# Final norm and output of the last token group reworked around transposed tiles, with the first norm's placement shifted

A Trainium2 kernel in Tile, reviewed for correctness before it was run.

## The reference

~~~python
import jax, jax.numpy as jnp
from jax import lax
import numpy as np
D_MODEL = 1024
BATCH = 1
SEQ = 1024
DEPTH = 1
D_MIX = D_MODEL
D_POOL = D_MIX // 2
D_LRU = D_MIX - D_POOL
POOL_WINDOWS = (2, 4, 8, 16)
N_POOL_GROUPS = len(POOL_WINDOWS)
POOL_GROUP_WIDTH = D_POOL // N_POOL_GROUPS
LRU_HEADS = 8
LRU_BLOCK = D_LRU // LRU_HEADS
CONV_WIDTH = 4
LRU_C = 8.0
D_FF = 4 * D_MODEL
PLE_DIM = 256
RMS_EPS = 1e-6
D_IN_PROJ = D_POOL + D_LRU + D_LRU
kernel_name = "hybrid_pool_rglru_block"
def rms_norm(x, g):
    xf = x.astype(jnp.float32)
    y = xf * lax.rsqrt(jnp.mean(xf * xf, axis=-1, keepdims=True) + RMS_EPS)
    return (y * g.astype(jnp.float32)).astype(x.dtype)
def multiscale_pool_mixer(u, pool_w, pool_b, pool_scale):
    B, S, _ = u.shape
    ug = u.reshape(B, S, N_POOL_GROUPS, POOL_GROUP_WIDTH).astype(jnp.float32)
    csum = jnp.cumsum(ug, axis=1)
    t = jnp.arange(S)
    outs = []
    for g, w in enumerate(POOL_WINDOWS):
        c = csum[:, :, g]
        c_lag = jnp.pad(c, ((0, 0), (w, 0), (0, 0)))[:, :S]
        count = jnp.minimum(t + 1, w).astype(jnp.float32)
        outs.append((c - c_lag) / count[None, :, None] - ug[:, :, g])
    d = jnp.stack(outs, axis=2).astype(u.dtype)
    y = jnp.einsum('bsgc,gcd->bsgd', d, pool_w) + pool_b
    return y.reshape(B, S, D_POOL) * pool_scale
def causal_depthwise_conv(u, w, b):
    S = u.shape[1]
    upad = jnp.pad(u, ((0, 0), (CONV_WIDTH - 1, 0), (0, 0)))
    y = b
    for k in range(CONV_WIDTH):
        y = y + upad[:, k:k + S] * w[k]
    return y
def _linear_recurrence_combine(c1, c2):
    a1, b1 = c1
    a2, b2 = c2
    return a1 * a2, a2 * b1 + b2
def rg_lru(u, gate_a_w, gate_a_b, gate_x_w, gate_x_b, lru_L):
    B, S, W = u.shape
    uh = u.reshape(B, S, LRU_HEADS, LRU_BLOCK)
    r = jax.nn.sigmoid(jnp.einsum('bshi,hij->bshj', uh, gate_a_w) + gate_a_b).reshape(B, S, W)
    i = jax.nn.sigmoid(jnp.einsum('bshi,hij->bshj', uh, gate_x_w) + gate_x_b).reshape(B, S, W)
    log_a = LRU_C * r.astype(jnp.float32) * jax.nn.log_sigmoid(lru_L.astype(jnp.float32))
    a = jnp.exp(log_a)
    mult = jnp.sqrt(-jnp.expm1(2.0 * log_a))
    is_first = (jnp.arange(S) == 0)[None, :, None]
    mult = jnp.where(is_first, 1.0, mult)
    b = mult * (i * u).astype(jnp.float32)
    _, h = lax.associative_scan(_linear_recurrence_combine, (a, b), axis=1)
    return h.astype(u.dtype)
def setup_inputs(seed: int = 0) -> dict:
    key = jax.random.key(seed)
    ks = jax.random.split(key, 24)
    f32 = jnp.float32
    nrm = lambda k, shape, scale: jax.random.normal(k, shape, f32) * scale
    gain = lambda k, shape: 1.0 + 0.05 * jax.random.normal(k, shape, f32)
    L = DEPTH
    rad = jnp.sqrt(jax.random.uniform(ks[12], (L, D_LRU), f32, 0.9 ** 2, 0.999 ** 2))
    lru_L = jnp.log(rad) - jnp.log1p(-rad)
    return {
        "x": jax.random.normal(ks[0], (BATCH, SEQ, D_MODEL), f32),
        "p": jax.random.normal(ks[1], (DEPTH, BATCH, SEQ, PLE_DIM), f32),
        "norm_mix_g": gain(ks[2], (L, D_MODEL)),
        "w_in": nrm(ks[3], (L, D_MODEL, D_IN_PROJ), D_MODEL ** -0.5),
        "pool_w": nrm(ks[4], (L, N_POOL_GROUPS, POOL_GROUP_WIDTH, POOL_GROUP_WIDTH), POOL_GROUP_WIDTH ** -0.5),
        "pool_b": nrm(ks[5], (L, N_POOL_GROUPS, POOL_GROUP_WIDTH), 0.01),
        "pool_scale": gain(ks[6], (L, D_POOL)),
        "conv_w": nrm(ks[7], (L, CONV_WIDTH, D_LRU), CONV_WIDTH ** -0.5),
        "conv_b": nrm(ks[8], (L, D_LRU), 0.01),
        "gate_a_w": nrm(ks[9], (L, LRU_HEADS, LRU_BLOCK, LRU_BLOCK), LRU_BLOCK ** -0.5),
        "gate_a_b": nrm(ks[10], (L, LRU_HEADS, LRU_BLOCK), 0.01),
        "gate_x_w": nrm(ks[11], (L, LRU_HEADS, LRU_BLOCK, LRU_BLOCK), LRU_BLOCK ** -0.5),
        "gate_x_b": nrm(ks[13], (L, LRU_HEADS, LRU_BLOCK), 0.01),
        "lru_L": lru_L,
        "w_out": nrm(ks[14], (L, D_MIX, D_MODEL), D_MIX ** -0.5),
        "norm_mlp_g": gain(ks[15], (L, D_MODEL)),
        "w_up": nrm(ks[16], (L, D_MODEL, D_FF), D_MODEL ** -0.5),
        "w_down": nrm(ks[17], (L, D_FF, D_MODEL), D_FF ** -0.5),
        "norm_ple_g": gain(ks[18], (L, D_MODEL)),
        "w_ple_gate": nrm(ks[19], (L, D_MODEL, D_MODEL), D_MODEL ** -0.5),
        "b_ple_gate": nrm(ks[20], (L, D_MODEL), 0.01),
        "w_ple_proj": nrm(ks[21], (L, PLE_DIM, D_MODEL), PLE_DIM ** -0.5),
        "norm_final_g": gain(ks[22], (D_MODEL,)),
    }
def reference(x, p, norm_mix_g, w_in, pool_w, pool_b, pool_scale, conv_w, conv_b,
              gate_a_w, gate_a_b, gate_x_w, gate_x_b, lru_L, w_out, norm_mlp_g,
              w_up, w_down, norm_ple_g, w_ple_gate, b_ple_gate, w_ple_proj, norm_final_g):
    h = x
    for l in range(DEPTH):
        z = rms_norm(h, norm_mix_g[l])
        proj = z @ w_in[l]
        u_pool = proj[..., :D_POOL]
        u_lru = proj[..., D_POOL:D_POOL + D_LRU]
        u_gate = proj[..., D_POOL + D_LRU:]
        y_pool = multiscale_pool_mixer(u_pool, pool_w[l], pool_b[l], pool_scale[l])
        xb = causal_depthwise_conv(u_lru, conv_w[l], conv_b[l])
        y_lru = rg_lru(xb, gate_a_w[l], gate_a_b[l], gate_x_w[l], gate_x_b[l], lru_L[l])
        y_lru = y_lru * jax.nn.gelu(u_gate)
        h = h + jnp.concatenate([y_pool, y_lru], axis=-1) @ w_out[l]
        z = rms_norm(h, norm_mlp_g[l])
        h = h + jnp.square(jax.nn.relu(z @ w_up[l])) @ w_down[l]
        z = rms_norm(h, norm_ple_g[l])
        gate = jax.nn.sigmoid(z @ w_ple_gate[l] + b_ple_gate[l])
        h = h + gate * (p[l] @ w_ple_proj[l])
    return rms_norm(h, norm_final_g)
_drawn_inputs = setup_inputs
def setup_inputs(seed=0):
    import zlib
    import numpy as np
    out = dict(_drawn_inputs(seed))
    spreads = {}
    factors = {'pool_b': 8.0,
     'conv_b': 6.399,
     'gate_a_b': 64.0,
     'gate_x_b': 64.0,
     'norm_ple_g': 23.814,
     'b_ple_gate': 200.0}
    for name, (base, spread) in spreads.items():
        noise = np.random.default_rng([zlib.crc32(name.encode()), seed]).standard_normal(out[name].shape)
        drawn = base * np.exp(spread * noise) if base else spread * noise
        out[name] = __import__('jax').numpy.asarray(drawn.astype(out[name].dtype))
    for name, factor in factors.items():
        out[name] = (out[name] * factor).astype(out[name].dtype)
    return out
~~~

## The kernel before

This version passed the check below.

Parts that the change does not touch are left out, as marked.

~~~python
from contextlib import ExitStack
import concourse.bass as bass
import concourse.tile as tile
from concourse import mybir
from concourse._compat import with_exitstack
F32 = mybir.dt.float32
F32R = mybir.dt.float32r
BF16 = mybir.dt.bfloat16
AF = mybir.ActivationFunctionType
ALU = mybir.AluOpType
P = 128
S = 1024
D = 1024
DFF = 4096
HALF = 512
EPS = 1e-6
WARM = 9
URGENT = 200
SOON = 20
AFTER = (), (), (0,), (1,), (2, 3), (4, 5), (6,)
AHEAD = ((0,), (1, 2), (3,), ())
IN = {("P5", 2): (0, 1), ("P5", 3): (2, 3), ("P3", 0): (4, 5), ("P3", 1): (6, 7)}
LATER = ((), (0, 1), (2, 3), (4, 5), (6, 7), (), ())
GROUPS = (slice(0, 512), slice(512, 1024), slice(512, 768), slice(768, 1024))
NT = D // P
ORDER = ((0, 1, 2, 3, 4, 5, 6, 7), (2, 3, 4, 5), (6, 7, 0, 1), (6, 7, 0, 1))
DONE = ((), (0, 1, 2, 3), (4, 5), (6, 7))
LAST = ((0, 1, 2, 3), (4, 5, 6, 7), (), ())
FETCH = ((0, 1, 2, 3), (), (0, 1), ())
NLRU = 4
NPOOL = 4
WINDOWS = (2, 4, 8, 16)
TAPS = 4
CHUNK = 16
NCHUNK = DFF // P // CHUNK
NPAIR = DFF // P // 2
PLE = 256
COLS = {}
# ... lines 39 to 45 left out
NVEC = _n
# ... lines 47 to 63 left out
):
    nc = tc.nc
    pool = ctx.enter_context(tc.tile_pool(name="pool", bufs=1))
    wp = ctx.enter_context(tc.tile_pool(name="wp", bufs=2))
    pp = ctx.enter_context(tc.tile_pool(name="pp", bufs=2, space=bass.MemoryType.PSUM))
    pd = ctx.enter_context(tc.tile_pool(name="pd", bufs=4, space=bass.MemoryType.PSUM))
    def fixed(name, dt):
        return pool.tile([P, S], dt, name=name)
    h_all = pool.tile([P, NT, S], F32, name="h")
    H = [h_all[:, i] for i in range(NT)]
    t_all = pool.tile([P, 6, S], F32, name="t")
    T = [t_all[:, i] for i in range(6)]
    recip_t = pool.tile([P, 16], F32, name="recip_t")
    a_all = pool.tile([P, 2 * NT * S + 64], F32R, name="a")
    def a_pair(i, n=0):
        return tuple(a_all[:, (2 * i + x) * S + n : (2 * i + x + 1) * S + n] for x in range(2))
    A = [a_pair(i) for i in range(NT)]
    spaces = {}
    def space(name, n, dt, side="left"):
        spaces[name] = ExitStack()
        sb = spaces[name].enter_context(tc.tile_pool(name=name, bufs=1, side=side))
        return [sb.tile([P, S], dt, name=f"{name}{i}") for i in range(n)]
# ... lines 86 to 89 left out
    R = fixed("rstd", F32)
    dram = ctx.enter_context(tc.tile_pool(name="act", bufs=1, space=bass.MemoryType.DRAM))
    ACT = [
        [
            [dram.tile([P, 2, 2, HALF], F32, name=f"act{c}_{g}_{tp}") for tp in range(CHUNK // 4)]
# ... lines 95 to 98 left out
    edge = ctx.enter_context(tc.tile_pool(name="edge", bufs=1, side="right"))
    spread = edge.tile([P, 72], F32, name="edge")
    B = pairs(space("y", 12, F32R)) + pairs(space("y2", 4, F32R, "right"))
    def bank(name):
        return pd.tile([P, HALF], F32, tag="pd", name=name)
    def banks(name):
        return pp.tile([P, S], F32, tag="pp", name=name)
    HALVES = FIRST, SECOND = slice(0, HALF), slice(HALF, S)
# ... lines 107 to 109 left out
    turn = []
    def psum(name, one=False):
        turn.append(name)
        if one or len(turn) % 2 == 1:
# ... lines 114 to 117 left out
    def turns(z):
        return z.rearrange("p (a j) -> p j a", a=2)
    def got(ps):
        if ps.shape[-1] > HALF:
            return ps.rearrange("p (b j a) -> p b a j", b=2, a=2)
        return ps.rearrange("p (j a) -> p a j", a=2)
    def by(x, ps):
        if ps.shape[-1] > HALF:
            return x.rearrange("p (b a j) -> p b a j", b=2, a=2)
        return x.rearrange("p (a j) -> p a j", a=2)
    def col(name, i):
        c = COLS[name] + i
        return vecs[:, c : c + 1]
    in_order = [True]
    def pin(ins):
        return tc.keep_in_program_order(ins) if in_order else ins
    lowest = []
    def split(src, hi, lo, g=None, eng=None):
        if g is None:
            first = pin(nc.scalar.activation(hi, src, AF.Copy))
# ... lines 138 to 142 left out
    def raw_tile(name):
        return wp.tile([P, S], F32, tag="raw", name=f"{name}_raw")
    def weight_tiles(name):
        return [wp.tile([P, S], F32R, tag=f"w{x}", name=f"{name}_{x}") for x in ("hi", "lo")]
    newest = []
    def load_weights(src, name, width=S, eng=None, queue=nc.sync, offset=0):
        raw = raw_tile(name)[:, :width]
        hi, lo = (t[:, :width] for t in weight_tiles(name))
# ... lines 151 to 176 left out
    def up_step(m, step):
# ... lines 178 to 208 left out
        if step == 1:
# ... lines 210 to 212 left out
            return w
        w = split_weights(name, b if step == 2 else s1)
        up_lower[m, step] = lowest[0]
        return w
    W, X, S2, early = {}, [], [], []
    KINDS = [(c, kind) for c in range(NCHUNK) for kind in ("P1", "P2", "P4", "P6", "P7", "P5", "P3")]
    PLACE = {"P1": (0, 0), "P7": (0, 1), "P2": (1, 0), "P3": (1, 1), "P4": (2, 0), "P5": (2, 1), "P6": (3, 0)}
    NOPS = len(KINDS)
    NQ = NT // 2
    def load_w(c, ij, q):
        if c < NCHUNK:
            nc.sync.dma_start(W[ij, q], w_down[c, ij, q])
    def load_x(n, tp):
        if n < NOPS:
            c, kind = KINDS[n]
            g, y = PLACE[kind]
            return nc.sync.dma_start(X[tp].rearrange("p (t s) -> p t s", t=2), ACT[c][g][tp][:, :, y])
    def down_step(c, kind, q):
        name = f"wd{c}_{kind}_{q}"
        w11, w12, w21, w22 = (W[ij, q] for ij in range(4))
        src, ij = {
            "P1": (w11, None), "P2": (w12, None), "P6": (S2[q] if S2 else None, None), "P7": (w21, 2),
            "P4": (w22, None), "P5": (w11, 0), "P3": (w12, 1),
        }[kind]
        hi, lo = early.pop() if early else weight_tiles(name)
        with tc.high_priority(SOON):
            split(src, hi, lo)
        if kind == "P4":
            dv(ALU.subtract, w21, w11, w21)
# ... lines 242 to 245 left out
        elif kind == "P7":
            dv(ALU.add, w11, S2[q], w11)
        if ij is not None:
            load_w(c + 1, ij, q)
        return hi, lo
# ... lines 251 to 253 left out
    ]
    todo += [(load_weights, w_in[i], f"wi{i}", S, None, nc.sync, URGENT * (i > 2)) for i in range(9)]
    todo += [(load_weights, w_out[o], f"wo{o}", S, None, nc.sync, URGENT * (o == 0)) for o in range(NT)]
    todo += [(up_step, m, step) for m in range(NPAIR) for step in range(4)]
    todo += [(down_step, c, kind, q) for c, kind in KINDS for q in range(NQ)]
    for g, os in enumerate(FETCH):
        todo += [(load_weights, w_gate[o], f"wg{g}_{o}") for o in os]
    todo.reverse()
    asked = []
# ... lines 263 to 266 left out
    def weights():
        ask()
        return asked.pop(0)
    def mm(parts, whi, wlo, zhi, zlo, first, last, only=None, more=False, held=False):
        outs = [
            (slice(hs.start + n, hs.start + min(n + HALF, w)), ps[:, n : min(n + HALF, w)])
            for hs, ps in parts
            for w in (hs.stop - hs.start,)
            for n in range(0, w, HALF)
            if only is None or hs.start + n == only.start
        ]
        for w, z in ((whi, zhi), (whi, zlo), (wlo, zhi)):
            for hs, ps in outs:
                ins = nc.tensor.matmul(
                    ps, w, turns(z[:, hs]),
                    start=first and z is zhi and w is whi,
                    stop=last and w is wlo,
                    skip_group_check=more,
                )
                if held:
                    tc.keep_in_program_order(ins)
                    held = False
    def kblk(t, k):
        return t[:, k * P : (k + 1) * P]
    vecs = pool.tile([P, NVEC], F32, name="vecs")
    nc.scalar.dma_start(vecs, vec)
    heat = pool.tile([P, P], BF16, name="heat")
    tc.keep_in_program_order(nc.vector.memset(heat, 1.0))
    nc.vector.memset(T[4][:, :P], 1.0)
    ones = pool.tile([P, P], F32R, name="ones")
    nc.vector.tensor_copy(ones, T[4][:, :P])
    ones_f = f32(ones)
    eps = pool.tile([P, 1], F32, name="eps")
    nc.scalar.activation(eps, ones_f[:, :1], AF.Copy, scale=EPS)
    class Norm:
        def __init__(self, name, acc, tmp, eng=None):
            self.name, self.acc, self.tmp = name, acc, tmp
            self.eng = eng or nc.vector
            self.n = {}
        def add(self, t, hs=slice(0, S)):
            n = self.n.get(hs.start, 0)
            if n == 0:
                pin(nc.scalar.activation(self.acc[:, hs], t[:, hs], AF.Square))
            else:
                sq = self.tmp[n % len(self.tmp)][:, hs]
                pin(nc.scalar.activation(sq, t[:, hs], AF.Square))
                self.eng.tensor_tensor(self.acc[:, hs], self.acc[:, hs], sq, ALU.add)
            self.n[hs.start] = n + 1
        def parts(self, hs):
            n = hs.stop - hs.start
            j = (hs.start // HALF) % 2
            return hl(2 * j)[:, :n], hl(2 * j + 1)[:, :n]
        def casts(self, halves=HALVES):
            for hs in halves:
                hi, lo = self.parts(hs)
                nc.scalar.activation(hi, self.acc[:, hs], AF.Copy)
                ins = nc.vector.tensor_tensor(lo, self.acc[:, hs], f32(hi), ALU.subtract)
                tc.keep_in_program_order(ins)
        def sums(self, halves=HALVES, cast=False):
            parts = []
            for hs in halves:
                hi, lo = self.parts(hs)
                o = bank(f"{self.name}_ps{hs.start}")[:, : hs.stop - hs.start]
                in_order[:] = [True] * cast
                if not cast:
                    nc.vector.tensor_copy(hi, self.acc[:, hs])
                    nc.vector.tensor_tensor(lo, self.acc[:, hs], f32(hi), ALU.subtract)
                pin(nc.tensor.matmul(o, ones, hi, start=True, stop=False))
                pin(nc.tensor.matmul(o, ones, lo, start=False, stop=True))
                in_order.clear()
                parts.append((hs, o))
            return parts
        def sums_of(self, hs, squares):
            o = bank(f"{self.name}_ps{hs.start}")[:, : hs.stop - hs.start]
            for n, sq in enumerate(squares):
                nc.tensor.matmul(o, ones_f, sq, start=n == 0, stop=n == len(squares) - 1)
            return [(hs, o)]
        def rstd(self, out, parts=None):
            for hs, o in parts or self.sums():
                r = out[:, hs]
                nc.vector.transpose(r, o)
                r = r.rearrange("p (b t) -> p b t", t=32)
                n = r.shape[1]
                few = spread[:, 16 * (hs.start // HALF) :][:, :n]
                nc.scalar.activation(few, r[:, :, 0], AF.Sqrt, bias=eps, scale=1.0 / D)
                nc.vector.reciprocal(few, few)
                nc.vector.transpose(r, few.unsqueeze(2).broadcast_to([P, n, 32]))
    def tables():
        one = ones_f[:, :16]
        tc.keep_in_program_order(
            nc.vector.tensor_tensor_scan(recip_t, one, one, 0.0, ALU.mult, ALU.add)
        )
        nc.vector.reciprocal(recip_t, recip_t)
        nc.sync.dma_start(T[5][:, FIRST], gates)
        nc.sync.dma_start(T[5][:, SECOND], pool_w)
    sp = pool.tile([P, 8, NLRU], F32, name="sp")
    neg, e, s, s2, poly, cpos, cneg, pool_bs = (sp[:, i] for i in range(8))
    def softplus():
        c0 = COLS["lru_l"]
        lv = vecs[:, c0 : c0 + NLRU]
        with tc.issue_after(lowest[0]):
            nc.vector.tensor_scalar_mul(neg, lv, -1.0)
        nc.vector.tensor_tensor(e, lv, neg, ALU.max)
        nc.scalar.activation(e, e, AF.Exp, scale=-1.0)
        nc.vector.tensor_scalar_add(s, e, 2.0)
        nc.vector.reciprocal(s, s)
        nc.vector.tensor_tensor(s, s, e, ALU.mult)
        nc.vector.tensor_tensor(s2, s, s, ALU.mult)
        nc.vector.memset(poly, 1.0 / 19)
        for n in range(8, -1, -1):
            nc.vector.tensor_tensor(poly, poly, s2, ALU.mult)
            nc.vector.tensor_scalar_add(poly, poly, 1.0 / (2 * n + 1))
        nc.vector.tensor_tensor(poly, poly, s, ALU.mult)
        nc.vector.tensor_scalar(neg, neg, 0.0, 8.0, ALU.max, ALU.mult)
        nc.vector.scalar_tensor_tensor(cpos, poly, 16.0, neg, ALU.mult, ALU.add)
        nc.vector.tensor_scalar_mul(cneg, cpos, -1.0)
        c_b, c_s = COLS["pool_b"], COLS["pool_s"]
        with tc.issue_after(lowest[0]):
            nc.vector.tensor_tensor(pool_bs, vecs[:, c_b : c_b + NPOOL], vecs[:, c_s : c_s + NPOOL], ALU.mult)
    norm = Norm("n0", T[0], T[1:3])
    ps_l = [psum(f"ps_l{o}") for o in range(3)]
    wide = heat.unsqueeze(1).broadcast_to([P, HALF // P, P])
    for _ in range(WARM):
        nc.tensor.matmul(ps_l[2][0][1][:, :HALF], heat, wide, start=True, stop=True)
    for k in range(NT):
        halves = HALVES if k < 2 else (slice(0, S),)
        if k == 1:
            whi, wlo = weights()
        for hs in halves:
            nc.sync.dma_start(H[k][:, hs], xT[k * P : (k + 1) * P, hs])
            if k == hs.start == 0:
                raw = raw_tile("wl0")[:, : 3 * P]
                whi, wlo = (t[:, : 3 * P] for t in weight_tiles("wl0"))
                nc.sync.dma_start(raw, w_lru[:P, :])
                pin(nc.vector.tensor_copy(whi, raw))
            split(H[k][:, hs], A[k][0][:, hs], A[k][1][:, hs], col("g_mix", k))
            if k > 1:
                whi, wlo = weights()
            if k == hs.start == 0:
                pin(nc.vector.tensor_tensor(wlo, raw, f32(whi), ALU.subtract))
        for i in AFTER[k] if k < len(AFTER) else (k,):
            norm.add(H[i])
        if k == NT - 1:
            in_order.clear()
            ask()
        if k == 2:
            softplus()
        if k == 3:
            tables()
        if k == NT - 1:
            norm.rstd(R)
        if k < 2:
            for hs in HALVES:
                for o in range(3):
                    mm(ps_l[o], kblk(whi, o), kblk(wlo, o), *A[k], k == 0, False, hs)
            continue
        for o in range(3):
            mm(ps_l[o], kblk(whi, o), kblk(wlo, o), *A[k], False, k == NT - 1)
    def project(i):
        whi, wlo = weights()
        ps = psum(f"ps_i{i}")
        for k in range(NT):
            mm(ps, kblk(whi, k), kblk(wlo, k), *A[k], k == 0, k == NT - 1)
        return ps
    def normed(dst, parts):
        for hs, ps in parts:
            nc.vector.tensor_tensor(by(dst[:, hs], ps), got(ps), by(R[:, hs], ps), ALU.mult)
    def conv(o, ps):
        u, xb = (H[6], T[4])[o % 2], H[o]
        normed(u, ps)
        nc.scalar.activation(
            xb, u, AF.Identity, bias=col("conv_b", o), scale=col("conv_w", 4 * o + TAPS - 1)
        )
        for j in range(1, TAPS):
            nc.vector.scalar_tensor_tensor(
                xb[:, j:], u[:, : S - j], col("conv_w", 4 * o + TAPS - 1 - j), xb[:, j:],
                ALU.mult, ALU.add,
            )
        split(xb, *B[4 + o])
    GATED = T[5], T[1], T[0], T[1]
    LSETS = ((H[4], H[5], H[6]), (H[7], T[3], T[4]))
    HEADS = slice(0, 64), slice(64, P)
    def ask_small():
        split(T[5], *small)
    def lru_gates(o):
# ... lines 452 to 455 left out
        halves = [
            [(hs.start + n, x[:, n : n + HALF]) for hs, x in parts for n in range(0, hs.stop - hs.start, HALF)]
            for parts in ps
        ]
        for n, (w, z) in enumerate(((hi, zhi), (hi, zlo), (lo, zhi))):
            for (at, x0), (_, x1) in zip(*halves):
                for r, x in zip(HEADS, (x0, x1)):
                    nc.tensor.matmul(
                        x, w[r, o * P : (o + 1) * P], turns(z[r, at : at + HALF]), start=n == 0, stop=n == 2
                    )
        with tc.issue_after(newest[0]):
            for dst, b, rows in ((rt, "ga_b", HEADS), (ct, "gx_b", HEADS[::-1])):
                for h, r in enumerate(rows):
                    for hs, part in ps[h]:
                        last = nc.scalar.activation(
                            by(dst[HEADS[h], hs], part), got(part[r]), AF.Sigmoid, bias=col(b, o)[r]
                        )
        nc.vector.tensor_tensor(H[o], H[o], ct, ALU.mult)
        return last.ins
    def lru_scan(pair, gates):
        for t in range(2):
            o = 2 * pair + t
            a, r, m = LSETS[t]
            with tc.issue_after(gates):
                nc.scalar.activation(a, r, AF.Exp, scale=cneg[:, o : o + 1])
                nc.scalar.activation(r, r, AF.Tanh, scale=cpos[:, o : o + 1])
                last = nc.scalar.activation(m, a, AF.Square).ins
            nc.vector.scalar_tensor_tensor(m, m, 1.0, r, ALU.add, ALU.mult)
        for t in range(2):
            o = 2 * pair + t
            a, r, m = LSETS[t]
            nc.scalar.activation(m, m, AF.Sqrt)
            nc.vector.memset(m[:, 0:1], 1.0)
            nc.vector.tensor_tensor(m, m, H[o], ALU.mult)
            nc.vector.tensor_tensor_scan(H[o], a, m, 0.0, ALU.mult, ALU.add)
        return last
    def gate_normed(o, ps):
        normed(GATED[o], ps)
    def gate_out(o):
        g = GATED[o]
        nc.scalar.activation(g, g, AF.Gelu_apprx_tanh)
        nc.vector.tensor_tensor(g, g, H[o], ALU.mult)
        split(g, *B[4 + o])
    def pool_windows(g, ps):
# ... lines 500 to 504 left out
        if w == 2:
            nc.vector.tensor_tensor(cur[:, 1:], u[:, 1:], u[:, : S - 1], ALU.add)
            nc.vector.tensor_copy(cur[:, :1], u[:, :1])
        else:
            nc.vector.tensor_tensor_scan(cur[:, :w], ones_f[:, :w], u[:, :w], 0.0, ALU.mult, ALU.add)
            nc.vector.tensor_tensor_scan(
                cur[:, w:], u[:, w:], u[:, : S - w], cur[:, w - 1 : w], ALU.add, ALU.subtract
            )
        nc.vector.tensor_tensor(cur[:, : w - 1], cur[:, : w - 1], recip_t[:, : w - 1], ALU.mult)
        nc.vector.tensor_tensor(cur[:, : w - 1], cur[:, : w - 1], u[:, : w - 1], ALU.subtract)
        nc.vector.scalar_tensor_tensor(
            cur[:, w - 1 :], cur[:, w - 1 :], 1.0 / w, u[:, w - 1 :], ALU.mult, ALU.subtract
        )
        split(cur, *B[g])
    def pool_mix(pair):
        whi, wlo = hl(1), hl(3)
        for t in range(2):
            g = 2 * pair + t
            y = (T[5], T[2])[t]
            ps = psum(f"ps_p{g}")
            mm(ps, kblk(whi, g), kblk(wlo, g), *B[g], True, True)
            for hs, part in ps:
                nc.scalar.activation(
                    by(y[:, hs], part), got(part), AF.Identity, bias=pool_bs[:, g : g + 1], scale=col("pool_s", g)
                )
            split(y, *B[g])
# ... lines 531 to 542 left out
    pool_mix(0)
    pool_windows(2, None)
    ps = project(4)
    lru_gates(2)
# ... lines 547 to 549 left out
    with tc.issue_after(last):
        pool_windows(3, None)
    gate_normed(0, ps)
    last = lru_scan(1, last)
# ... lines 554 to 558 left out
    for o in (2, 3):
        gate_normed(o, project(5 + o))
        gate_out(o)
    norm = Norm("n1", T[4], T[5:])
    def out_parts(o, w, ps, ks):
        whi, wlo = w
# ... lines 565 to 567 left out
    for o in range(NT):
        nc.sync.dma_start(H[o], xT[o * P : (o + 1) * P, :])
        if o == 0:
            out_w = {0: weights(), 1: asked.pop(0)}
# ... lines 572 to 574 left out
        elif o == 1:
            ask()
        else:
            out_w[o], out_ps[o] = weights(), psum(f"ps_o{o}")
        out_parts(o, out_w[o], out_ps[o], range(NT - 2, NT) if o < 2 else range(NT))
# ... lines 580 to 607 left out
    def mlp_bank(name):
        turn.append(name)
        return banks(name)[:, :HALF] if len(turn) % 3 == 0 else bank(name)
    def product(ps, w, operand, ts=range(4), n=4, more=False):
        (whi, wlo) = w
        for t in ts:
            zhi, zlo = operand(t)
            mm([(FIRST, ps)], kblk(whi, t), kblk(wlo, t), zhi, zlo, t == 0 and not more, t == n - 1, more=more)
    def add(to, x, y=None, eng=None):
        (eng or nc.vector).tensor_tensor(to, to if y is None else y, x, ALU.add)
    def add_got(to, ps, y=None):
        add(by(to, ps), got(ps), None if y is None else by(y, ps))
    def add_both(to, ps):
# ... lines 621 to 690 left out
    def up_pair(m):
# ... lines 692 to 701 left out
        if m > 1:
            store_up = finish_up(*done.pop())
            if m < NPAIR - 1:
                store_up()
        else:
            norm.rstd(R, norm.sums(cast=True))
            leave("hl")
        wa, wb = weights()
# ... lines 710 to 720 left out
        if m == 1:
            with tc.issue_after(up_lower[1, 2]):
                finish_up(*done.pop())()
        wa, _ = weights()
        p5 = of("P5", wa)
        if m == NPAIR - 1:
            for tp in range(1, NQ):
                prepare(0, tp)
        with tc.issue_after(up_fourth[0]) if m < NPAIR - 1 else ExitStack():
            add_both(cc[:, :, SECOND], p5)
        add(c12, s)
        done.append((m, cc))
    def preload_down():
        for q in range(2):
# ... lines 735 to 756 left out
    def z3(k, hs):
        pair = Z[k // 2] if hs.start < HALF else a_pair(k // 2, 48)
        n = (k % 2) * HALF + hs.start % HALF
        return [x[:, n : n + hs.stop - hs.start] for x in pair]
    def ple_in(o, hs, norm):
        split(H[o][:, hs], *z3(o, hs), col("g_ple", o))
        norm.add(H[o], hs)
    def down(n):
        c, kind = KINDS[n]
# ... lines 766 to 768 left out
        for q in range(NQ):
            w = weights() if n or q else asked.pop(0)
            if last and kind == "P5":
                if q == 0:
                    for k in range(2):
                        nc.sync.dma_start(T[4 + k], pT[k * P : (k + 1) * P, :])
                        nc.sync.dma_start(T[2 + k], w_proj[k * P : (k + 1) * P, :])
                elif q == 2:
                    open_ple()
# ... lines 778 to 781 left out
            if n == q == 0:
                leave("w0")
                S2[:] = *space("s2", 2, F32), *T[4:]
                finish_up(*done.pop())()
                for ij, i in ((1, 2), (1, 3), (3, 0), (2, 0), (3, 1), (2, 1)):
                    load_w(0, ij, i)
            if n == 1 and q in (1, 2):
                for ij in (3, 2):
                    load_w(0, ij, 1 + q)
# ... lines 791 to 803 left out
            elif kind == "P5":
                add_both(h_all[:, 2 * q : 2 * q + 2, SECOND], x)
            else:
                add_got(c12, x)
            for tp in AHEAD[q] if n else AHEAD[q - 1]:
                prepare(n + 1, tp)
            if last:
# ... lines 811 to 819 left out
        small[:] = tiles[8:]
        Z[:] = pairs(tiles[:8])
    def open_proj():
        leave("wd1")
        leave("wu")
        B[:4] = pairs(space("proj", 8, F32R, "right"))
        B[4:] = [a_pair(i, 64) for i in range(4, NT)]
        for k in range(2):
            split(T[4 + k], *B[k], eng=nc.vector)
        for k in range(2):
            split(T[2 + k], *B[2 + k], eng=nc.vector)
            ple.append((*B[k], *B[2 + k]))
    up_first()
    for m in range(1, NPAIR):
        up_pair(m)
    norm2 = Norm("n2", T[0], T[1:2])
    for n in range(NOPS):
        down(n)
    open_proj()
    def first_sums(norm=norm2):
        norm.rstd(R, norm.sums((FIRST,), cast=True))
    norm2 = Norm("n2b", T[0], T[1:3])
    fin = Norm("n3", T[0], T[1:3])
    rfin = T[5]
    gate_p, held, squares = {}, [], [T[0][:, GROUPS[-1]]]
    root = pool.tile([P, 1], F32, name="root")
    def ple_psum(g, hs, o, apart):
        turn.append(o)
        if len(turn) % 2 == 1 and not apart:
            ps = banks(f"ps_e{g}_{o}")
            pair = ps[:, :HALF], ps[:, HALF:]
        else:
            pair = bank(f"ps_e{g}_{o}"), bank(f"ps_j{g}_{o}")
        return [x[:, : hs.stop - hs.start] for x in pair]
    def ple_gate(g, hs, o, pg, held=False):
        if o in FETCH[g]:
            gate_p[o] = weights()
        whi, wlo = gate_p[o]
        for k in range(NT):
            zhi, zlo = z3(k, hs)
            mm(
                [(slice(0, hs.stop - hs.start), pg)], kblk(whi, k), kblk(wlo, k), zhi, zlo,
                k == 0, k == NT - 1, held=held and k == 0,
            )
    def ple_proj(hs, o, pj):
        for k, (hi, lo, wh, wl) in enumerate(ple):
            mm([(hs, pj)], kblk(wh, o), kblk(wl, o), hi, lo, k == 0, k == len(ple) - 1)
    def ple_out(hs, o, pg, pj, add=True, then=None):
        t = T[3 + o % 2][:, : hs.stop - hs.start]
        hv = H[o][:, hs]
        nc.vector.tensor_tensor(by(t, pg), got(pg), by(R[:, hs], pg), ALU.mult)
        pin(nc.scalar.activation(t, t, AF.Sigmoid, bias=col("b_ple", o)))
        e = t
        if then:
            then(t)
            e = T[3 + (o + 1) % 2][:, : hs.stop - hs.start]
        nc.vector.tensor_tensor(by(e, pj), by(t, pj), got(pj), ALU.mult)
        nc.vector.tensor_tensor(hv, hv, e, ALU.add)
        if add:
            fin.add(H[o], hs)
    n_end = NT * (S - GROUPS[-1].start)
    out_v = out[:, : NT * S - n_end].rearrange("p (o s) -> p o s", o=NT)
    out_end = out[:, NT * S - n_end :].rearrange("p (o s) -> p o s", o=NT)
    def store(os, hs):
        nc.sync.dma_start(out_v[:, os, hs], h_all[:, os, hs])
    def finish(hs, os):
        if 0 in os:
            fin.rstd(rfin, fin.sums((hs,)))
        if hs != FIRST:
            for o in os[::4]:
                x = h_all[:, o : o + 4, hs]
                n = hs.stop - hs.start
                nc.vector.tensor_tensor(x, x, rfin[:, hs].unsqueeze(1).broadcast_to([P, 4, n]), ALU.mult)
                store(slice(o, o + 4), hs)
            return
        for o in os:
            hv = H[o][:, hs]
            nc.vector.scalar_tensor_tensor(hv, hv, col("g_fin", o), rfin[:, hs], ALU.mult, ALU.mult)
            if o % 4 == 3:
                store(slice(o - 3, o + 1), hs)
    def gain(o, hs):
        return nc.scalar.activation(H[o][:, hs], H[o][:, hs], AF.Identity, scale=col("g_fin", o))
    def finish_last(hs, end, squares):
        fin.rstd(rfin, fin.sums_of(hs, squares))
        gain(end, hs)
        n = hs.stop - hs.start
        done = t_all[:, 1:3].rearrange("p a s -> p (a s)")[:, : NT * n].rearrange("p (o s) -> p o s", o=NT)
        r = rfin[:, hs].unsqueeze(1).broadcast_to([P, 2, n])
        low = end // 2 * 2
        for o in [*(o for o in range(0, NT, 2) if o != low), low]:
            os = slice(o, o + 2)
            nc.vector.tensor_tensor(done[:, os], h_all[:, os, hs], r, ALU.mult)
            nc.sync.dma_start(out_end[:, os], done[:, os])
    END = len(GROUPS) - 1
    for g, hs in enumerate(GROUPS):
        last = len(ORDER[g]) - 1
        if g == END:
            fin.n[hs.start] = len(ORDER[1])
        for n, o in enumerate(ORDER[g]):
            end = g == END and n == last
            pg, pj = ple_psum(g, hs, o, end)
            if g == 0 and n < 2:
                ple_gate(g, hs, o, pg, n == 1)
                held.append((o, pg, pj))
                if n == 0:
                    first_sums()
                    continue
                for o, pg, pj in held:
                    ple_proj(hs, o, pj)
                for o, pg, pj in held:
                    ple_out(hs, o, pg, pj)
            elif end:
                ple_gate(g, hs, o, pg)
                ple_proj(hs, o, pj)
            else:
                ple_proj(hs, o, pj)
                ple_gate(g, hs, o, pg)
            if g == 0 and 1 <= n < 5:
                raw = wp.tile([P, S], F32, tag="raw", name=f"wg0_{n + 3}_raw")
                nc.sync.dma_start(raw, w_gate[n + 3])
                split(raw, *B[n + 3])
                gate_p[n + 3] = B[n + 3]
            if (g > 0 or n > 1) and not end:
                ple_out(hs, o, pg, pj, g < END or n < last - 1)
            if g == 0 and n > 0:
                for o in LATER[n - 1]:
                    ple_in(o, SECOND, norm2)
                if n == NT - 2:
                    norm2.rstd(R, norm2.sums((SECOND,)))
            if g == 1:
                gain(o, hs)
                finish(FIRST, DONE[n])
            if g == END - 1:
                gain(o, hs)
            if g == END and n < last - 1:
                gain(o, hs)
            if end:
                prev = ORDER[g][n - 1]
                sqs = [T[1 + i][:, hs] for i in range(2)]
                def between(t):
                    pin(nc.scalar.activation(sqs[0], H[prev][:, hs], AF.Square))
                    pin(nc.scalar.activation(root, t[:, :1], AF.Sqrt))
                    pin(gain(prev, hs))
                in_order[:] = [True]
                ple_out(hs, o, pg, pj, False, between)
                in_order.clear()
                nc.vector.tensor_tensor(sqs[1], H[o][:, hs], H[o][:, hs], ALU.mult)
                squares += sqs
            if g == END:
                finish(GROUPS[END - 1], LAST[n])
    finish_last(GROUPS[-1], ORDER[-1][-1], squares)
    leave("ple")
    leave("proj")
def kernel(
    x, p, norm_mix_g, w_in, pool_w, pool_b, pool_scale, conv_w, conv_b,
    gate_a_w, gate_a_b, gate_x_w, gate_x_b, lru_L, w_out, norm_mlp_g,
    w_up, w_down, norm_ple_g, w_ple_gate, b_ple_gate, w_ple_proj, norm_final_g,
):
    import numpy as np
    import concourse.bacc as bacc
    from concourse.bass_utils import run_bass_kernel_spmd
    def c(a):
        return np.ascontiguousarray(a)
    def cols(a):
        return np.asarray(a).reshape(-1, P).T
    def tiles(w):
        w = np.asarray(w)
        return c(w.reshape(w.shape[0] // P, P, w.shape[1] // P, P).transpose(2, 1, 0, 3)).reshape(
            w.shape[1] // P, P, w.shape[0]
        )
    wi = np.asarray(w_in)[0]
    first = wi[:, 512 : 512 + 3 * P]
    rest = np.concatenate([wi[:, 512 + 3 * P : 1024], wi[:, :512], wi[:, 1024:]], axis=1)
    conv = np.asarray(conv_w)[0].reshape(TAPS, NLRU, P).transpose(2, 1, 0).reshape(P, NLRU * TAPS)
    gx_b = np.roll(cols(gate_x_b), 64, axis=0)
    vec = np.concatenate(
        [
            cols(norm_mix_g), cols(norm_mlp_g), cols(norm_ple_g), cols(norm_final_g), cols(pool_b),
            cols(pool_scale), conv, cols(conv_b), cols(gate_a_b), gx_b, cols(lru_L),
            cols(b_ple_gate),
        ],
        axis=1,
    )
    ga, gx = (np.asarray(g)[0].reshape(NLRU, 2, 64, 64) for g in (gate_a_w, gate_x_w))
    gates = np.stack([np.stack([ga[:, 0], gx[:, 0]], 2), np.stack([gx[:, 1], ga[:, 1]], 2)])
    gates = gates.transpose(0, 2, 1, 3, 4)
    wu = np.asarray(w_up)[0].reshape(NT // 2, 2, P, NPAIR, 2, P).transpose(3, 2, 4, 1, 0, 5)
    wd = np.asarray(w_down)[0].reshape(NCHUNK, CHUNK // 2, 2, P, NT // 2, 2, P).transpose(0, 5, 2, 4, 3, 1, 6)
    ins = {
        "xT": c(np.asarray(x)[0].T),
        "pT": c(np.asarray(p)[0, 0].T),
        "vec": c(vec),
        "w_lru": c(first),
        "w_in": tiles(rest),
        "pool_w": c(np.asarray(pool_w)[0].transpose(1, 0, 2)).reshape(P, NPOOL * P),
        "gates": c(gates).reshape(P, NLRU * P),
        "w_out": tiles(np.asarray(w_out)[0]),
        "w_up": c(wu).reshape(NPAIR, P, 2 * D),
        "w_down": c(wd).reshape(NCHUNK, 4, NT // 2, P, S),
        "w_gate": tiles(np.asarray(w_ple_gate)[0]),
        "w_proj": c(np.asarray(w_ple_proj)[0]),
    }
    nc = bacc.Bacc("TRN2", target_bir_lowering=False, num_devices=1, dynamic_dma_scratch_size=2048)
    args = [
        nc.dram_tensor(f"in_{n}", a.shape, mybir.dt.from_np(a.dtype), kind="ExternalInput").ap()
        for n, a in ins.items()
    ]
    args.append(nc.dram_tensor("out", (P, NT * S), F32, kind="ExternalOutput").ap())
    with tile.TileContext(nc) as tc:
        block_kernel(tc, *args)
    r = run_bass_kernel_spmd(nc, [{f"in_{n}": a for n, a in ins.items()}], core_ids=[0])
    out = np.split(np.asarray(r.results[0]["out"]), [NT * GROUPS[-1].start], axis=1)
    out = np.concatenate([a.reshape(P, NT, -1) for a in out], axis=2)
    return c(out.transpose(2, 1, 0)).reshape(1, S, D)
~~~

## The change

The tail of the kernel is shortened. The last 256 tokens are transposed in 32x32 blocks as each channel tile becomes ready, so the final reciprocal root can be applied as a per-partition scalar instead of being spread back over the columns. The sum of squares is split into two 128-token halves in separate PSUM banks, the scaling is shared between ScalarE and VectorE, and four stores leave as their blocks finish. The host undoes the block layout. At the start of the kernel, the first norm's sums now sit behind two of the three last projection steps.

~~~diff
--- before.py
+++ after.py
@@ -335,13 +335,8 @@
                 pin(nc.tensor.matmul(o, ones, lo, start=False, stop=True))
                 in_order.clear()
                 parts.append((hs, o))
             return parts
-        def sums_of(self, hs, squares):
-            o = bank(f"{self.name}_ps{hs.start}")[:, : hs.stop - hs.start]
-            for n, sq in enumerate(squares):
-                nc.tensor.matmul(o, ones_f, sq, start=n == 0, stop=n == len(squares) - 1)
-            return [(hs, o)]
         def rstd(self, out, parts=None):
             for hs, o in parts or self.sums():
                 r = out[:, hs]
                 nc.vector.transpose(r, o)
@@ -412,16 +407,16 @@
         if k == 2:
             softplus()
         if k == 3:
             tables()
-        if k == NT - 1:
-            norm.rstd(R)
         if k < 2:
             for hs in HALVES:
                 for o in range(3):
                     mm(ps_l[o], kblk(whi, o), kblk(wlo, o), *A[k], k == 0, False, hs)
             continue
         for o in range(3):
+            if k == NT - 1 and o == 2:
+                norm.rstd(R)
             mm(ps_l[o], kblk(whi, o), kblk(wlo, o), *A[k], False, k == NT - 1)
     def project(i):
         whi, wlo = weights()
         ps = psum(f"ps_i{i}")
@@ -840,9 +835,9 @@
         norm.rstd(R, norm.sums((FIRST,), cast=True))
     norm2 = Norm("n2b", T[0], T[1:3])
     fin = Norm("n3", T[0], T[1:3])
     rfin = T[5]
-    gate_p, held, squares = {}, [], [T[0][:, GROUPS[-1]]]
+    gate_p, held = {}, []
     root = pool.tile([P, 1], F32, name="root")
     def ple_psum(g, hs, o, apart):
         turn.append(o)
         if len(turn) % 2 == 1 and not apart:
@@ -863,24 +858,22 @@
             )
     def ple_proj(hs, o, pj):
         for k, (hi, lo, wh, wl) in enumerate(ple):
             mm([(hs, pj)], kblk(wh, o), kblk(wl, o), hi, lo, k == 0, k == len(ple) - 1)
-    def ple_out(hs, o, pg, pj, add=True, then=None):
+    def ple_out(hs, o, pg, pj, add=True):
         t = T[3 + o % 2][:, : hs.stop - hs.start]
         hv = H[o][:, hs]
         nc.vector.tensor_tensor(by(t, pg), got(pg), by(R[:, hs], pg), ALU.mult)
         pin(nc.scalar.activation(t, t, AF.Sigmoid, bias=col("b_ple", o)))
-        e = t
-        if then:
-            then(t)
-            e = T[3 + (o + 1) % 2][:, : hs.stop - hs.start]
-        nc.vector.tensor_tensor(by(e, pj), by(t, pj), got(pj), ALU.mult)
-        nc.vector.tensor_tensor(hv, hv, e, ALU.add)
+        nc.vector.tensor_tensor(by(t, pj), by(t, pj), got(pj), ALU.mult)
+        nc.vector.tensor_tensor(hv, hv, t, ALU.add)
         if add:
             fin.add(H[o], hs)
     n_end = NT * (S - GROUPS[-1].start)
     out_v = out[:, : NT * S - n_end].rearrange("p (o s) -> p o s", o=NT)
-    out_end = out[:, NT * S - n_end :].rearrange("p (o s) -> p o s", o=NT)
+    out_end = out[:, NT * S - n_end :].rearrange("p (b x) -> p b x", b=n_end // S * 4)
+    turned_all = t_all[:, 1:3].rearrange("p a s -> p (a s)").rearrange("p (b o j) -> p b o j", o=NT, j=32)
+    turned_flat = t_all[:, 1:3].rearrange("p a s -> p (a s)").rearrange("p (b x) -> p b x", x=32 * NT)
     def store(os, hs):
         nc.sync.dma_start(out_v[:, os, hs], h_all[:, os, hs])
     def finish(hs, os):
         if 0 in os:
@@ -898,22 +891,76 @@
             if o % 4 == 3:
                 store(slice(o - 3, o + 1), hs)
     def gain(o, hs):
         return nc.scalar.activation(H[o][:, hs], H[o][:, hs], AF.Identity, scale=col("g_fin", o))
-    def finish_last(hs, end, squares):
-        fin.rstd(rfin, fin.sums_of(hs, squares))
-        gain(end, hs)
+    def turned(o, src=None):
+        src = H[o][:, GROUPS[-1]] if src is None else src
+        return nc.vector.transpose(turned_all[:, :, o], src)
+    def ple_last(hs, prev, o, pg, pj):
         n = hs.stop - hs.start
-        done = t_all[:, 1:3].rearrange("p a s -> p (a s)")[:, : NT * n].rearrange("p (o s) -> p o s", o=NT)
-        r = rfin[:, hs].unsqueeze(1).broadcast_to([P, 2, n])
-        low = end // 2 * 2
-        for o in [*(o for o in range(0, NT, 2) if o != low), low]:
-            os = slice(o, o + 2)
-            nc.vector.tensor_tensor(done[:, os], h_all[:, os, hs], r, ALU.mult)
-            nc.sync.dma_start(out_end[:, os], done[:, os])
+        m = n // 2
+        t, e = (T[3 + i % 2][:, :n] for i in (o, o + 1))
+        before, own = (T[3 + i][:, HALF : HALF + n] for i in range(2))
+        scaled = T[3][:, HALF + n :][:, :n]
+        hv = H[o][:, hs]
+        cuts = slice(0, m), slice(m, n)
+        in_order[:] = [True]
+        pin(nc.scalar.activation(before, H[prev][:, hs], AF.Square))
+        pin(gain(prev, hs))
+        pin(nc.vector.tensor_tensor(by(t, pg), got(pg), by(R[:, hs], pg), ALU.mult))
+        pin(nc.scalar.activation(t, t, AF.Sigmoid, bias=col("b_ple", o)))
+        pin(nc.scalar.activation(root, t[:, :1], AF.Sqrt))
+        pin(turned(prev))
+        pin(nc.vector.tensor_tensor(by(e, pj), by(t, pj), got(pj), ALU.mult))
+        sums = [bank(f"n3_ps{hs.start}_{i}")[:, :m] for i in range(2)]
+        for x, cut in zip(sums, cuts):
+            for i, sq in enumerate((T[0][:, hs], before)):
+                nc.tensor.matmul(x, ones_f, sq[:, cut], start=i == 0, stop=False)
+        for x, cut in zip(sums, cuts):
+            pin(nc.vector.tensor_tensor(hv[:, cut], hv[:, cut], e[:, cut], ALU.add))
+            pin(nc.vector.tensor_tensor(own[:, cut], hv[:, cut], hv[:, cut], ALU.mult))
+            nc.tensor.matmul(x, ones_f, own[:, cut], start=False, stop=True)
+        pin(nc.scalar.activation(scaled, hv, AF.Identity, scale=col("g_fin", o)))
+        few = spread[:, 16:24]
+        def roots(i):
+            r = rfin[:, hs][:, cuts[i]]
+            pin(nc.vector.transpose(r, sums[i]))
+            x = few[:, 4 * i : 4 * i + 4]
+            pin(nc.scalar.activation(x, r.rearrange("p (b t) -> p b t", t=32)[:, :, 0], AF.Sqrt, bias=eps, scale=1.0 / D))
+            return x
+        def inverse(x):
+            pin(nc.vector.reciprocal(x, x))
+        def on_act(b):
+            x = turned_flat[:, b]
+            pin(nc.scalar.activation(x, x, AF.Identity, scale=few[:, b : b + 1]))
+        def on_dve(b):
+            x = turned_flat[:, b]
+            pin(nc.vector.tensor_scalar_mul(x, x, few[:, b : b + 1]))
+        def leave_for(bs):
+            nc.sync.dma_start(out_end[:, bs], turned_flat[:, bs])
+        a = roots(0)
+        pin(turned(o, scaled))
+        inverse(a)
+        on_dve(0)
+        on_act(1)
+        leave_for(slice(0, 2))
+        b = roots(1)
+        on_dve(2)
+        on_act(3)
+        leave_for(slice(2, 4))
+        inverse(b)
+        on_act(6)
+        on_dve(4)
+        on_dve(5)
+        leave_for(slice(4, 6))
+        on_dve(7)
+        leave_for(slice(6, 8))
+        in_order.clear()
     END = len(GROUPS) - 1
     for g, hs in enumerate(GROUPS):
         last = len(ORDER[g]) - 1
+        if g == 1:
+            fin.tmp = T[3:5]
         if g == END:
             fin.n[hs.start] = len(ORDER[1])
         for n, o in enumerate(ORDER[g]):
             end = g == END and n == last
@@ -950,25 +997,16 @@
                 gain(o, hs)
                 finish(FIRST, DONE[n])
             if g == END - 1:
                 gain(o, hs)
+                turned(ORDER[1][n])
             if g == END and n < last - 1:
                 gain(o, hs)
+                turned(o)
             if end:
-                prev = ORDER[g][n - 1]
-                sqs = [T[1 + i][:, hs] for i in range(2)]
-                def between(t):
-                    pin(nc.scalar.activation(sqs[0], H[prev][:, hs], AF.Square))
-                    pin(nc.scalar.activation(root, t[:, :1], AF.Sqrt))
-                    pin(gain(prev, hs))
-                in_order[:] = [True]
-                ple_out(hs, o, pg, pj, False, between)
-                in_order.clear()
-                nc.vector.tensor_tensor(sqs[1], H[o][:, hs], H[o][:, hs], ALU.mult)
-                squares += sqs
+                ple_last(hs, ORDER[g][n - 1], o, pg, pj)
             if g == END:
                 finish(GROUPS[END - 1], LAST[n])
-    finish_last(GROUPS[-1], ORDER[-1][-1], squares)
     leave("ple")
     leave("proj")
 def kernel(
     x, p, norm_mix_g, w_in, pool_w, pool_b, pool_scale, conv_w, conv_b,
@@ -1028,6 +1066,7 @@
     with tile.TileContext(nc) as tc:
         block_kernel(tc, *args)
     r = run_bass_kernel_spmd(nc, [{f"in_{n}": a for n, a in ins.items()}], core_ids=[0])
     out = np.split(np.asarray(r.results[0]["out"]), [NT * GROUPS[-1].start], axis=1)
-    out = np.concatenate([a.reshape(P, NT, -1) for a in out], axis=2)
+    most, end = out[0].reshape(P, NT, -1), out[1].reshape(P // 32, 32, -1, NT, 32)
+    out = np.concatenate([most, end.transpose(0, 4, 3, 2, 1).reshape(P, NT, -1)], axis=2)
     return c(out.transpose(2, 1, 0)).reshape(1, S, D)
~~~

## The check

The check is the build for the chip, then a run in the instruction-level simulator with its race detector on. The run must end, and the outputs must be finite and agree with the reference within bounds. The ways it can end:

A. it passes
B. a data race: two accesses to the same memory (SBUF, PSUM or DRAM) that nothing orders, a PSUM bank conflict among them
C. a semaphore race: a wait that different increments can meet, or an increment or clear that is not ordered with a wait and can change what the wait sees
D. deadlock or hang: instructions wait on each other for ever, whether the build finds the cycle, the simulator stops, or the run times out
E. NaN or inf turns up in an output or on the way
F. wrong values: finite, but they differ from the reference by more than the check allows
G. a read of memory that was never written or still holds another tile's data, or an access out of bounds
H. the build refuses the kernel: no space, an operand or instruction that the hardware rules do not allow, or a check of the builder such as low-precision accumulation
I. the chip stops the program with an error

## The review, before the run

**Layout of the turned block.** `turned_all` views T[1] and T[2], 2048 floats, as `(b o j)` = 8 x 8 x 32. A 32x32 block transpose puts channel 32q+i, token 32b+j at partition 32q+j, position `[b, o, i]`. The host reshapes to `(4, 32, 8, NT, 32)` = (q, j, b, o, i) and transposes by `(0, 4, 3, 2, 1)` to (q, i, o, b, j), which is channel, tile, token. `out_end` has `b = 2048 // 1024 * 4 = 8` rows of 256, the same as `turned_flat`. These agree.

**The scale.** All rows of `sums[i]` are equal because the weights are `ones_f`. After the transpose, `[:, :, 0]` gives partition 32q+j the sum for token 32b+j. `few[:, 4 * i : 4 * i + 4]` holds blocks 0–3 and then 4–7, so `few[:, b : b + 1]` matches `turned_flat[:, b]`. Blocks 0, 2, 4, 5, 7 go to VectorE and 1, 3, 6 to ScalarE, each once and before its store is traced.

**Coverage of tiles.**
- Tiles 2–5 are gained over 512:1024 in group 1 and turned in group 2.
- Tiles 6 and 7 are gained and turned in group 3.
- Tile 0 goes through `gain(prev, hs)` and `turned(prev)`, and tile 1 through `scaled`.
- `finish` on 512:768 does not touch columns 768:1024.

**Coverage of squares.** T[0][:, 768:1024] holds tiles 2–5 from group 1, plus 6 and 7, since `n < last - 1` allows only n = 0, 1. `before` adds tile 0, squared ahead of its in-place gain, and `own` adds tile 1 ahead of its gain. That makes eight tiles.

**Scratch reuse.** T[1:3] would collide with the turned data, so `fin.tmp = T[3:5]` from group 1.
- Its squares use columns 512 and up, while `ple_out` uses 0:512 or 0:256 of the same tiles.
- In `ple_last`, `t` = T[4][:, :256], `e` = T[3][:, :256], `before` and `own` = columns 512:768 of T[3] and T[4], and `scaled` = T[3][:, 768:1024]. All are disjoint.
- Group 0's squares in T[1:3] precede the first `turned`. Tile orders that reuse by access.

**PSUM.** The final step uses pg, pj and two sums, which is four `pd` tiles against `bufs=4`. Earlier tiles are released by work that does not depend on this step. The two sum groups are open together but in different banks, so one `start` cannot clear the other's written-bits (Trainium skill, "PSUM — Partial Sum Buffer"). Each transpose reads only after its own `stop=True` matmul.

**Pinned order.**
- VectorE runs: transpose r0, turn tile 1, invert a, mul 0, transpose r1, mul 2, invert b, mul 4, 5, 7.
- ScalarE runs: scaled, root 0, act 1, root 1, act 3, act 6.
- Scaled needs the two VectorE adds, which come earlier. Act 1 needs invert a. Invert b needs root 1, which needs transpose r1. There is no cycle.

**Stores.** Each DMA reads two blocks after their scalings, and Tile orders this. `out_v` and `out_end` are disjoint ranges of `out`. The `spread[:, 16:24]` reuse after group 2's norm is one tracked tile.

**First norm.** `norm.rstd(R)` runs after all eight squares are added and before any reader of R. Two `pd` tiles for ps_l1 plus two sums fit four slots, as before. `in_order` is already cleared there.

**Numerics.** Sums stay fp32, and the halved products are the same arithmetic. The root's argument includes `eps`, so it stays positive.

**Least trusted place.** `nc.vector.transpose(turned_all[:, :, o], src)` has a [128, 8, 32] output and a [128, 256] input. Earlier transposes had equal shapes on both sides. Counts agree and the 32-wide runs match the blocks, so element order is right if the builder accepts unequal ranks. The matmuls already pair a 2-D output with a 3-D moving operand, but that is another instruction. Nothing shown states the rule for transpose.

Chances: A 83%, B 3%, C 1%, D 3%, E 1%, F 3%, G 1%, H 5%, I 0%.
Forecast: A

## The result

The version passed the check. It also gave the right result on a Trainium2 chip.

## Which parts matter

Each of these was run through the same check:

- the change without its part at lines 339 to 343 (from `def sums_of(self, hs, squares):`) of the kernel before: passed the check
- the change without its part at lines 416 to 424 (from `if k == NT - 1:`) of the kernel before: passed the check

## Why

The version passed, and it gave the right result on the chip. No failing try is shown. What follows is read from the code, except where a run is named.

**Block layout.** `turned_all` splits T[1] and T[2], 2048 floats a partition, into 8 blocks, 8 tiles and 32 columns. With 32x32 blocks, channel 32q+i of token 32b+j lands on partition 32q+j at `[b, o, i]`. The host reads (q, j, b, o, i) and applies `end.transpose(0, 4, 3, 2, 1)`, giving (q, i, o, b, j). That is channel, tile and token in order. Swapping any two of those axes would give finite wrong values (not run).

**The scalar per partition.** All rows of each sum are equal, because the weights are `ones_f`. After `nc.vector.transpose(r, sums[i])`, column 0 of block b on partition 32q+j holds the sum for token 32b+j. `turned_flat[:, b]` holds that same token on that partition, so `few[:, b : b + 1]` is the right scale. `inverse(a)` precedes blocks 0 to 3 and `inverse(b)` precedes blocks 4 to 7. Scaling a block before its inverse would multiply by the root (not run).

**Scratch.** `fin.tmp = T[3:5]` from group 1 on keeps new squares out of T[1:3], where the turned tiles collect from group 2. With the old scratch, group 3's squares for tiles 6 and 7 would go to columns 768:1024 of T[1] and T[2]. Those are blocks 3 and 7, already holding tiles 2 to 5. The accesses would be ordered, so the fault would be wrong values and not a race (not run).

**Eight squares, each once.** `fin.n[hs.start] = len(ORDER[1])` makes group 3 add to what group 1 left in T[0][:, 768:1024] instead of starting over. That gives tiles 2–5, then 6 and 7. `before` adds tile 0 and is taken ahead of `pin(gain(prev, hs))`. `own` adds tile 1 and reads `hv`, while the gained copy goes to `scaled`. Squaring after the in-place gain would put the gain into the sum (not run).

**Two open PSUM groups.** `sums` makes two `bank()` tiles, and the PSUM page of the Trainium skill says a starting matmul clears written-bits over its whole bank in the quadrants it writes, here all four. In one shared bank, the second start would clear the first group's bits. On the chip, the later `own` matmul with `start=False` would then overwrite seven tiles' squares (not run). With pg and pj, the step uses four `pd` tiles, which is exactly `bufs=4`.

**Pinned orders.** After the two adds and own squares, on VectorE: transpose sum 0, turn tile 1, invert a, block 0, transpose sum 1, block 2, invert b, blocks 4, 5, 7. On ScalarE: scaled, root 0, block 1, root 1, block 3, block 6. Each cross-engine need between VectorE and ScalarE points to something traced earlier, so the two lists form no cycle. Tile's dependencies order each store after its two scalings.

**First norm.** `norm.rstd(R)` now sits before the third projection's last step. All eight `norm.add` calls are already traced, and `normed` reads R only later. The run that kept the old placement passed too, so either position passes the check.

**What the runs do not settle.** The other partial run kept `sums_of`, which nothing calls after the change, so it says little. No run isolates the tail: the new scratch, the split sums, the pins or the turned stores. Whether any `pin` is needed for correctness is not shown.

## On a chip

PSUM bank conflicts are among the faults that the check itself looks for. Here the stated result is that the version was also right on a Trainium2 chip, so for this version correctness is not left open. No measurement shown tells whether the tail became faster.

## The review in hindsight

The forecast was right. The step that decided it was the index algebra: following channel and token through the block transpose, the scale column and the host's `transpose(0, 4, 3, 2, 1)`, together with listing which group squares and turns each of the eight tiles. Writing out both pinned lists showed no cycle between VectorE and ScalarE in the scaling steps.

The place it trusted least, `nc.vector.transpose(turned_all[:, :, o], src)` with a 3-D output and a 2-D input, was a fair doubt. Earlier calls had matching shapes, and the pass shows that the builder takes the pair and keeps element order.

There are two gaps in the argument, though neither changed the outcome. It said T[0][:, 768:1024] holds tiles 2–5 "plus 6 and 7, since `n < last - 1` allows only n = 0, 1". That condition shows which tiles are added, not that they add to the old sum. The line that does so is `fin.n[hs.start] = len(ORDER[1])`; without it `Norm.add` would take its `n == 0` branch and overwrite the accumulator.

It also closed the slot question with "Earlier tiles are released by work that does not depend on this step" without quoting that work. The previous trip's `ple_out`, which reads both its `pg` and its `pj`, is traced before `ple_last`, and that is the line to cite.

## What to carry to other kernels

When an output is stored in a transposed block layout, follow one element's channel and token through the device view, the per-partition scale and the host's inverse permutation, with the sizes written out. When a scratch tile becomes long-lived storage, list every later writer of it and check that each was moved. When one sum is split into two groups that are open together, check that they sit in different PSUM banks, because a starting matmul clears the written-bits of its whole bank in the quadrants it writes.
